# The per-feature gain folded into the transposed activations between the first network's final norm and the second block's input projection

A Trainium2 kernel in Tile, reviewed for correctness before it was run.

## The reference

~~~python
import math
import jax, jax.numpy as jnp
from jax import lax
import numpy as np
D_MODEL = 2048
BATCH = 1
SEQ = 256
DEPTH = 2
DIFF_HEADS = 8
DIFF_QK_DIM = 64
DIFF_V_DIM = 128
DIFF_WIDTH = DIFF_HEADS * DIFF_V_DIM
MLA_HEADS = 8
MLA_Q_RANK = 512
MLA_KV_RANK = 512
MLA_NOPE_DIM = 128
MLA_ROPE_DIM = 64
MLA_V_DIM = 128
MLA_WIDTH = MLA_HEADS * MLA_V_DIM
MIX_WIDTH = DIFF_WIDTH + MLA_WIDTH
IN_SIZES = (
    DIFF_HEADS * 2 * DIFF_QK_DIM,
    DIFF_HEADS * 2 * DIFF_QK_DIM,
    DIFF_WIDTH,
    DIFF_WIDTH,
    MLA_Q_RANK,
    MLA_KV_RANK,
    MLA_ROPE_DIM,
    MLA_WIDTH,
)
IN_WIDTH = sum(IN_SIZES)
ROPE_THETA = 10000.0
NUM_BUCKETS = 32
MAX_DISTANCE = 128
BLOCK_Q = 128
EPS = 1e-6
NEG_INF = -1e30
def _rms_norm(x, g):
    xf = x.astype(jnp.float32)
    y = xf * lax.rsqrt(jnp.mean(xf * xf, axis=-1, keepdims=True) + EPS)
    return (y * g.astype(jnp.float32)).astype(x.dtype)
def _rope_tables(seq):
    pos = jnp.arange(seq, dtype=jnp.float32)
    inv = 1.0 / (ROPE_THETA ** (jnp.arange(0, MLA_ROPE_DIM, 2, dtype=jnp.float32) / MLA_ROPE_DIM))
    ang = pos[:, None] * inv[None, :]
    ang = jnp.concatenate([ang, ang], axis=-1)
    return jnp.cos(ang), jnp.sin(ang)
def _apply_rope(x, cos, sin):
    half = x.shape[-1] // 2
    x1, x2 = x[..., :half], x[..., half:]
    rot = jnp.concatenate([-x2, x1], axis=-1)
    return x * cos.astype(x.dtype) + rot * sin.astype(x.dtype)
def _t5_bucket(dist):
    n = jnp.maximum(dist, 0)
    max_exact = NUM_BUCKETS // 2
    nf = jnp.maximum(n, 1).astype(jnp.float32)
    large = max_exact + (jnp.log(nf / max_exact) / math.log(MAX_DISTANCE / max_exact)
                         * (NUM_BUCKETS - max_exact)).astype(jnp.int32)
    large = jnp.minimum(large, NUM_BUCKETS - 1)
    return jnp.where(n < max_exact, n, large)
def _block_sweep(one_block, seq):
    starts = jnp.arange(seq // BLOCK_Q, dtype=jnp.int32) * BLOCK_Q
    out = lax.map(one_block, starts)
    out = jnp.moveaxis(out, 0, 1)
    b, nb, q, h, dv = out.shape
    return out.reshape(b, nb * q, h, dv)
def _diff_attention(q, k, v, lam, bias_table):
    seq = q.shape[1]
    kpos = jnp.arange(seq, dtype=jnp.int32)
    scale = DIFF_QK_DIM ** -0.5
    table = bias_table.astype(jnp.float32)
    def one_block(start):
        qb = lax.dynamic_slice_in_dim(q, start, BLOCK_Q, axis=1)
        s = jnp.einsum('bqhmd,bkhmd->bmhqk', qb, k).astype(jnp.float32) * scale
        dist = (start + jnp.arange(BLOCK_Q, dtype=jnp.int32))[:, None] - kpos[None, :]
        bias = jnp.transpose(table[_t5_bucket(dist)], (2, 0, 1))
        s = jnp.where((dist >= 0)[None, None, None], s + bias[None, None], NEG_INF)
        p = jax.nn.softmax(s, axis=-1)
        w = p[:, 0] - lam * p[:, 1]
        return jnp.einsum('bhqk,bkhd->bqhd', w.astype(v.dtype), v)
    return _block_sweep(one_block, seq)
def _mla_attention(q_nope, q_rope, k_nope, k_rope, v):
    seq = q_nope.shape[1]
    kpos = jnp.arange(seq, dtype=jnp.int32)
    scale = (MLA_NOPE_DIM + MLA_ROPE_DIM) ** -0.5
    def one_block(start):
        qn = lax.dynamic_slice_in_dim(q_nope, start, BLOCK_Q, axis=1)
        qr = lax.dynamic_slice_in_dim(q_rope, start, BLOCK_Q, axis=1)
        s = (jnp.einsum('bqhd,bkhd->bhqk', qn, k_nope)
             + jnp.einsum('bqhr,bkr->bhqk', qr, k_rope)).astype(jnp.float32) * scale
        dist = (start + jnp.arange(BLOCK_Q, dtype=jnp.int32))[:, None] - kpos[None, :]
        s = jnp.where((dist >= 0)[None, None], s, NEG_INF)
        p = jax.nn.softmax(s, axis=-1)
        return jnp.einsum('bhqk,bkhd->bqhd', p.astype(v.dtype), v)
    return _block_sweep(one_block, seq)
def first_inputs(seed: int = 0) -> dict:
    key = jax.random.key(seed)
    ks = jax.random.split(key, 12)
    f32 = jnp.float32
    x = jax.random.normal(ks[0], (BATCH, SEQ, D_MODEL), f32)
    norm_g = 1.0 + 0.02 * jax.random.normal(ks[1], (DEPTH, D_MODEL), f32)
    w_in = jax.random.normal(ks[2], (DEPTH, D_MODEL, IN_WIDTH), f32) * D_MODEL ** -0.5
    diff_lambda = 0.1 * jax.random.normal(ks[3], (DEPTH, 4, DIFF_QK_DIM), f32)
    diff_subln_g = 1.0 + 0.02 * jax.random.normal(ks[4], (DEPTH, DIFF_V_DIM), f32)
    rel_bias_table = 0.2 * jax.random.normal(ks[5], (NUM_BUCKETS, DIFF_HEADS), f32)
    mla_q_norm_g = 1.0 + 0.02 * jax.random.normal(ks[6], (DEPTH, MLA_Q_RANK), f32)
    w_uq = jax.random.normal(ks[7], (DEPTH, MLA_Q_RANK, MLA_HEADS * (MLA_NOPE_DIM + MLA_ROPE_DIM)), f32) * MLA_Q_RANK ** -0.5
    mla_kv_norm_g = 1.0 + 0.02 * jax.random.normal(ks[8], (DEPTH, MLA_KV_RANK), f32)
    w_ukv = jax.random.normal(ks[9], (DEPTH, MLA_KV_RANK, MLA_HEADS * (MLA_NOPE_DIM + MLA_V_DIM)), f32) * MLA_KV_RANK ** -0.5
    w_out = jax.random.normal(ks[10], (DEPTH, MIX_WIDTH, D_MODEL), f32) * MIX_WIDTH ** -0.5
    final_norm_g = 1.0 + 0.02 * jax.random.normal(ks[11], (D_MODEL,), f32)
    return {"x": x, "norm_g": norm_g, "w_in": w_in, "diff_lambda": diff_lambda,
            "diff_subln_g": diff_subln_g, "rel_bias_table": rel_bias_table,
            "mla_q_norm_g": mla_q_norm_g, "w_uq": w_uq, "mla_kv_norm_g": mla_kv_norm_g,
            "w_ukv": w_ukv, "w_out": w_out, "final_norm_g": final_norm_g}
def first_block(x, norm_g, w_in, diff_lambda, diff_subln_g, rel_bias_table,
              mla_q_norm_g, w_uq, mla_kv_norm_g, w_ukv, w_out, final_norm_g):
    b, seq, _ = x.shape
    cos, sin = _rope_tables(seq)
    split_points = [int(v) for v in np.cumsum(IN_SIZES)[:-1]]
    for l in range(DEPTH):
        h = _rms_norm(x, norm_g[l])
        proj = jnp.einsum('bsd,de->bse', h, w_in[l])
        q_a, k_a, v_a, z_a, c_q, c_kv, k_r, z_b = jnp.split(proj, split_points, axis=-1)
        lambda_init = 0.8 - 0.6 * math.exp(-0.3 * l)
        lp = diff_lambda[l].astype(jnp.float32)
        lam = (jnp.exp(jnp.sum(lp[0] * lp[1])) - jnp.exp(jnp.sum(lp[2] * lp[3])) + lambda_init)
        qa = q_a.reshape(b, seq, DIFF_HEADS, 2, DIFF_QK_DIM)
        ka = k_a.reshape(b, seq, DIFF_HEADS, 2, DIFF_QK_DIM)
        va = v_a.reshape(b, seq, DIFF_HEADS, DIFF_V_DIM)
        o_a = _diff_attention(qa, ka, va, lam, rel_bias_table)
        o_a = _rms_norm(o_a, diff_subln_g[l]) * (1.0 - lambda_init)
        o_a = o_a.reshape(b, seq, DIFF_WIDTH) * jax.nn.silu(z_a)
        q_b = jnp.einsum('bsr,re->bse', _rms_norm(c_q, mla_q_norm_g[l]), w_uq[l])
        q_b = q_b.reshape(b, seq, MLA_HEADS, MLA_NOPE_DIM + MLA_ROPE_DIM)
        q_nope, q_rope = q_b[..., :MLA_NOPE_DIM], q_b[..., MLA_NOPE_DIM:]
        q_rope = _apply_rope(q_rope, cos[:, None, :], sin[:, None, :])
        kv = jnp.einsum('bsr,re->bse', _rms_norm(c_kv, mla_kv_norm_g[l]), w_ukv[l])
        kv = kv.reshape(b, seq, MLA_HEADS, MLA_NOPE_DIM + MLA_V_DIM)
        k_nope, v_b = kv[..., :MLA_NOPE_DIM], kv[..., MLA_NOPE_DIM:]
        k_rope = _apply_rope(k_r, cos, sin)
        o_b = _mla_attention(q_nope, q_rope, k_nope, k_rope, v_b)
        o_b = o_b.reshape(b, seq, MLA_WIDTH) * jax.nn.silu(z_b)
        mixed = jnp.concatenate([o_a, o_b], axis=-1)
        x = x + jnp.einsum('bse,ed->bsd', mixed, w_out[l])
    return _rms_norm(x, final_norm_g)
DEPTH_2 = 1
N_MEM = 256
D_MIX = D_MODEL
D_CONV = 3 * D_MIX // 8
D_POOL = 3 * D_MIX // 8
D_XATT = D_MIX // 4
CONV_HEAD_DIM = 128
CONV_HEADS = D_CONV // CONV_HEAD_DIM
CONV_WIDTH = 3
POOL_WINDOWS = (2, 4, 8, 16)
POOL_GROUPS = len(POOL_WINDOWS)
POOL_GROUP_DIM = D_POOL // POOL_GROUPS
XATT_HEADS = 4
XATT_HEAD_DIM = D_XATT // XATT_HEADS
D_FF = ((8 * D_MODEL // 3 + 255) // 256) * 256
FFN_CONV_WIDTH = 3
D_IN = 3 * D_CONV + D_POOL + D_XATT
def rmsnorm(x, g):
    xf = x.astype(jnp.float32)
    y = xf * lax.rsqrt(jnp.mean(xf * xf, axis=-1, keepdims=True) + EPS)
    return (y * g.astype(jnp.float32)).astype(x.dtype)
def causal_dwconv(u, w):
    k = w.shape[0]
    s = u.shape[1]
    up = jnp.pad(u, ((0, 0), (k - 1, 0), (0, 0)))
    out = w[k - 1] * u
    for j in range(k - 1):
        out = out + w[j] * up[:, j:j + s]
    return out
def causal_pool_minus_self(v):
    s = v.shape[1]
    vf = v.astype(jnp.float32)
    c = jnp.pad(jnp.cumsum(vf, axis=1), ((0, 0), (1, 0), (0, 0), (0, 0)))
    t = jnp.arange(s, dtype=jnp.float32)[None, :, None]
    outs = []
    for g, k in enumerate(POOL_WINDOWS):
        cg = c[:, :, g]
        hi = cg[:, 1:]
        lo = jnp.pad(cg[:, :s + 1 - k], ((0, 0), (k - 1, 0), (0, 0)))
        cnt = jnp.minimum(t + 1.0, float(k))
        outs.append((hi - lo) / cnt - vf[:, :, g])
    return jnp.stack(outs, axis=2).astype(v.dtype)
def second_inputs(seed: int = 0) -> dict:
    key = jax.random.key(seed)
    ks = jax.random.split(key, 18)
    f32 = jnp.float32
    nrm = lambda k, shape, scale: (jax.random.normal(k, shape, f32) * scale)
    gain = lambda k, shape: 1.0 + 0.05 * jax.random.normal(k, shape, f32)
    L = DEPTH_2
    return {
        "x": jax.random.normal(ks[0], (BATCH, SEQ, D_MODEL), f32),
        "mem": jax.random.normal(ks[1], (BATCH, N_MEM, D_MODEL), f32),
        "g_mix": gain(ks[2], (L, D_MODEL)),
        "g_mem": gain(ks[3], (L, D_MODEL)),
        "w_in": nrm(ks[4], (L, D_MODEL, D_IN), D_MODEL ** -0.5),
        "conv_w": nrm(ks[5], (L, CONV_WIDTH, D_CONV), CONV_WIDTH ** -0.5),
        "pool_w": nrm(ks[6], (L, POOL_GROUPS, POOL_GROUP_DIM, POOL_GROUP_DIM), POOL_GROUP_DIM ** -0.5),
        "pool_scale": gain(ks[7], (L, D_POOL)),
        "w_kv": nrm(ks[8], (L, D_MODEL, 2 * D_XATT), D_MODEL ** -0.5),
        "w_out": nrm(ks[9], (L, D_MIX, D_MODEL), D_MIX ** -0.5),
        "g_ffn": gain(ks[10], (L, D_MODEL)),
        "w_up": nrm(ks[11], (L, D_MODEL, 2 * D_FF), D_MODEL ** -0.5),
        "ffn_conv_w": nrm(ks[12], (L, FFN_CONV_WIDTH, 2 * D_FF), FFN_CONV_WIDTH ** -0.5),
        "ffn_conv_b": nrm(ks[13], (L, 2 * D_FF), 0.01),
        "w_down": nrm(ks[14], (L, D_FF, D_MODEL), D_FF ** -0.5),
        "g_final": gain(ks[15], (D_MODEL,)),
    }
def second_block(x, mem, g_mix, g_mem, w_in, conv_w, pool_w, pool_scale, w_kv, w_out,
              g_ffn, w_up, ffn_conv_w, ffn_conv_b, w_down, g_final):
    b, s, _ = x.shape
    split_pts = [D_CONV, 2 * D_CONV, 3 * D_CONV, 3 * D_CONV + D_POOL]
    att_scale = 1.0 / math.sqrt(XATT_HEAD_DIM)
    for l in range(DEPTH_2):
        h = rmsnorm(x, g_mix[l])
        z = h @ w_in[l]
        cb, cc, cx, pv, q = jnp.split(z, split_pts, axis=-1)
        conv_out = cb * causal_dwconv(cc * cx, conv_w[l])
        pooled = causal_pool_minus_self(pv.reshape(b, s, POOL_GROUPS, POOL_GROUP_DIM))
        pool_out = jnp.einsum('bsgc,gcd->bsgd', pooled, pool_w[l]).reshape(b, s, D_POOL)
        pool_out = pool_out * pool_scale[l]
        m = rmsnorm(mem, g_mem[l])
        kv = m @ w_kv[l]
        k, v = jnp.split(kv, 2, axis=-1)
        k = k.reshape(b, N_MEM, XATT_HEADS, XATT_HEAD_DIM)
        v = v.reshape(b, N_MEM, XATT_HEADS, XATT_HEAD_DIM)
        qh = q.reshape(b, s, XATT_HEADS, XATT_HEAD_DIM)
        scores = jnp.einsum('bshd,bmhd->bhsm', qh, k).astype(jnp.float32) * att_scale
        probs = jax.nn.softmax(scores, axis=-1).astype(x.dtype)
        att = jnp.einsum('bhsm,bmhd->bshd', probs, v).reshape(b, s, D_XATT)
        mix = jnp.concatenate([conv_out, pool_out, att], axis=-1)
        x = x + mix @ w_out[l]
        h = rmsnorm(x, g_ffn[l])
        u = causal_dwconv(h @ w_up[l], ffn_conv_w[l]) + ffn_conv_b[l]
        gate, val = jnp.split(u, 2, axis=-1)
        x = x + (jax.nn.silu(gate) * val) @ w_down[l]
    return rmsnorm(x, g_final)
def setup_inputs(seed=0):
    out = dict(first_inputs(seed))
    for name, value in second_inputs(seed + 1).items():
        if name != "x":
            out[name + "_2"] = value
    return out
def reference(
    x, norm_g, w_in, diff_lambda, diff_subln_g, rel_bias_table, mla_q_norm_g, w_uq,
    mla_kv_norm_g, w_ukv, w_out, final_norm_g, mem_2, g_mix_2, g_mem_2, w_in_2, conv_w_2,
    pool_w_2, pool_scale_2, w_kv_2, w_out_2, g_ffn_2, w_up_2, ffn_conv_w_2, ffn_conv_b_2,
    w_down_2, g_final_2,
):
    x = first_block(
        x, norm_g, w_in, diff_lambda, diff_subln_g, rel_bias_table, mla_q_norm_g, w_uq,
        mla_kv_norm_g, w_ukv, w_out, final_norm_g,
    )
    return second_block(
        x, mem_2, g_mix_2, g_mem_2, w_in_2, conv_w_2, pool_w_2, pool_scale_2, w_kv_2, w_out_2,
        g_ffn_2, w_up_2, ffn_conv_w_2, ffn_conv_b_2, w_down_2, g_final_2,
    )
_drawn_inputs = setup_inputs
def setup_inputs(seed=0):
    import zlib
    import numpy as np
    out = dict(_drawn_inputs(seed))
    spreads = {}
    factors = {'diff_subln_g': 5.209,
     'mla_q_norm_g': 8.0,
     'mla_kv_norm_g': 8.0,
     'g_mem_2': 8.0,
     'ffn_conv_b_2': 22.634,
     'pool_scale_2': 7.294,
     'g_ffn_2': 4.304}
    for name, (base, spread) in spreads.items():
        noise = np.random.default_rng([zlib.crc32(name.encode()), seed]).standard_normal(out[name].shape)
        drawn = base * np.exp(spread * noise) if base else spread * noise
        out[name] = __import__('jax').numpy.asarray(drawn.astype(out[name].dtype))
    for name, factor in factors.items():
        out[name] = (out[name] * factor).astype(out[name].dtype)
    return out
~~~

## The kernel before

This version gave wrong values:

~~~text
output 0 (1, 256, 2048): relative error 5.041e-02 (under 2e-2 is asked for); farthest at (0, 205, 109): 0.192873015999794 for 0.5301099419593811
~~~

~~~python
import math
from contextlib import ExitStack
import numpy as np
import concourse.bass as bass
import concourse.tile as tile
from concourse import mybir
from concourse._compat import with_exitstack
F32 = mybir.dt.float32
F32R = mybir.dt.float32r
BF16 = mybir.dt.bfloat16
I32 = mybir.dt.int32
AF = mybir.ActivationFunctionType
ALU = mybir.AluOpType
AX = mybir.AxisListType
S = 256
D = 2048
KT = D // 128
DEPTH = 2
EPS = 1e-6
NEG = -1e30
D_FF = 5632
NU = 28
@with_exitstack
def net_kernel(ctx: ExitStack, tc: tile.TileContext, A: dict, out: bass.AP):
    nc = tc.nc
    PSUM = bass.MemoryType.PSUM
    cp = ctx.enter_context(tc.tile_pool(name="const", bufs=1))
    rawp = ctx.enter_context(tc.tile_pool(name="raw", bufs=3))
    hip = ctx.enter_context(tc.tile_pool(name="hi", bufs=3))
    lop = ctx.enter_context(tc.tile_pool(name="lo", bufs=3))
    units = ctx.enter_context(tc.tile_pool(name="units", bufs=NU))
    tp = ctx.enter_context(tc.tile_pool(name="tmp", bufs=2))
    pg = ctx.enter_context(tc.tile_pool(name="pg", bufs=4, space=PSUM))
    pss = ctx.enter_context(tc.tile_pool(name="pss", bufs=1, space=PSUM))
    pst = ctx.enter_context(tc.tile_pool(name="pst", bufs=1, space=PSUM))
    pso = ctx.enter_context(tc.tile_pool(name="pso", bufs=1, space=PSUM))
    drp = ctx.enter_context(tc.tile_pool(name="drp", bufs=1, space=bass.MemoryType.DRAM))
    V, SC, PE, GP, SY = nc.vector, nc.scalar, nc.tensor, nc.gpsimd, nc.sync
    def unit(shape, dt=F32, name="unit"):
        return units.tile(shape, dt, tag="u4", name=name)
    xin = A["x"][0].rearrange("(t p) d -> p t d", p=128)
    xdram = drp.tile([2, 4, 128, 2, 512], F32, name="xdram")
    def load_x(src, n):
        t = unit([128, 2, 512], F32, f"x{n}")
        SY.dma_start(t, src)
        return t
    x0 = [load_x(xin[:, :, n * 512:(n + 1) * 512], n) for n in range(4)]
    ident = cp.tile([128, 128], F32, name="ident")
    SC.dma_start(ident, A["ident"])
    vecs = [
        ("norm_g", A["norm_g"], 32), ("gf", A["final_norm_g"], 16), ("g_mix", A["g_mix_2"], 16),
        ("g_mem", A["g_mem_2"], 16), ("g_ffn", A["g_ffn_2"], 16), ("qg", A["mla_q_norm_g"], 8),
        ("kvg", A["mla_kv_norm_g"], 8), ("psc", A["pool_scale_2"], 6), ("sub", A["diff_subln_g"], 2),
    ]
    vec2 = [("cw", A["conv_w_2"], 18), ("fw", A["ffn_conv_w_2"], 264), ("fb", A["ffn_conv_b_2"], 88)]
    def flat_rows(ap):
        n = len(ap.shape)
        if n == 1:
            f = ap
        elif n == 2:
            f = ap.rearrange("a b -> (a b)")
        else:
            f = ap.rearrange("a b c -> (a b c)")
        return f.rearrange("(r p) -> r p", p=128)
    cols = {}
    def load_cols(group, name, total, q):
        dst = cp.tile([128, total], F32, name=name)
        base = 0
        parts = []
        for key, ap, n in group:
            cols[key] = dst[:, base:base + n]
            parts.append((base, n, flat_rows(ap)))
            base += n
        for b0 in range(0, total, 128):
            n0 = min(128, total - b0)
            st = tp.tile([128, 128], F32, tag="stage", name=f"{name}_s")
            for base, n, rows in parts:
                lo, hi = max(base, b0), min(base + n, b0 + n0)
                if lo < hi:
                    q.dma_start(st[lo - b0:hi - b0, :], rows[lo - base:hi - base, :])
            pt = pst.tile([128, 128], F32, tag="t", name=f"{name}_t")
            PE.transpose(pt[:, 0:n0], st[0:n0, :], ident[0:n0, 0:n0])
            V.tensor_copy(dst[:, b0:b0 + n0], pt[:, 0:n0])
    load_cols(vecs, "gains", 120, SC)
    def rsqrt(v, n, name):
        y = tp.tile([128, n], F32, tag=f"rs_y{n}", name=f"{name}_y")
        t = tp.tile([128, n], F32, tag=f"rs_t{n}", name=f"{name}_t")
        V.tensor_scalar(y.bitcast(I32), v.bitcast(I32), -0.5, 1597463007.0, ALU.mult, ALU.add)
        for _ in range(3):
            V.tensor_tensor(t, y, y, ALU.mult)
            V.scalar_tensor_tensor(t, t, -0.5, v, ALU.mult, ALU.mult)
            V.scalar_tensor_tensor(y, t, 1.5, y, ALU.add, ALU.mult)
        return y
    def mean_eps(ssq, dim, n, name):
        v = tp.tile([128, n], F32, tag=f"rs_v{n}", name=f"{name}_v")
        V.tensor_scalar(v, ssq, 1.0 / dim, EPS, ALU.mult, ALU.add)
        return v
    def square_sum(src, acc):
        j = tp.tile([128, 512], BF16, tag="junk", name="junk")
        SC.activation(j[:, 0:src.shape[-1]], src, AF.Square, accum_out=acc)
    def split(hi, lo, src, g=None):
        if g is None:
            SC.copy(hi, src)
            V.tensor_tensor(lo, src, hi.bitcast(F32), ALU.subtract)
        else:
            SC.activation(hi, src, AF.Copy, scale=g)
            V.scalar_tensor_tensor(lo, src, g, hi.bitcast(F32), ALU.mult, ALU.subtract)
    def norm_rows(ssq4, dim, name):
        s2 = tp.tile([128, 2], F32, tag="ssq2", name=f"{name}_s2")
        V.tensor_reduce(s2, ssq4, AX.X, ALU.add)
        return rsqrt(mean_eps(s2, dim, 2, name), 2, name)
    def keep(src, n, name):
        k = cp.tile([128, n], F32, name=name)
        V.tensor_copy(k, src)
        return k
    ones = cp.tile([128, 128], F32, name="ones")
    V.memset(ones, 1.0)
    def bcast(col, name):
        p = pst.tile([128, 256], F32, tag="t", name=f"{name}_p")
        for t in range(2):
            dg = tp.tile([128, 128], F32, tag="stage", name=f"{name}_d")
            V.tensor_scalar(dg, ident, col[:, t:t + 1], None, ALU.mult)
            PE.matmul(p[:, t * 128:(t + 1) * 128], ones, dg, start=True, stop=True)
        r = cp.tile([128, 256], F32, name=name)
        V.tensor_copy(r, p)
        return r
    def load_w(view, k0, nk, ncols):
        raw = rawp.tile([128, nk, ncols], F32, tag="raw", name="raw")
        SY.dma_start(raw, view[:, k0:k0 + nk, :])
        items = []
        step = max(1, min(nk, 1024 // ncols))
        for j in range(0, nk, step):
            m = min(step, nk - j)
            hi = hip.tile([128, m, ncols], F32R, tag="hi", name="hi")
            lo = lop.tile([128, m, ncols], F32R, tag="lo", name="lo")
            SC.copy(hi, raw[:, j:j + m, :])
            V.tensor_tensor(lo, raw[:, j:j + m, :], hi.bitcast(F32), ALU.subtract)
            items.append([(k0 + j + i, hi[:, i, :], lo[:, i, :]) for i in range(m)])
        return items
    class GemmA:
        def __init__(self, nkt, ncols, name="ga"):
            self.n = 3 * nkt
            self.w = ncols
            self.p = [pg.tile([128, 512], F32, tag="g", name=f"{name}{t}") for t in range(2)]
            self.c = [0, 0]
        def feed(self, items, act):
            for t in range(2):
                for kt, hi, lo in items:
                    a = act(kt)
                    ah = a[:, 0, t * 128:(t + 1) * 128]
                    al = a[:, 1, t * 128:(t + 1) * 128]
                    for l, r in ((ah, hi), (al, hi), (ah, lo)):
                        PE.matmul(self.p[t][:, 0:self.w], l, r,
                                  start=self.c[t] == 0, stop=self.c[t] == self.n - 1)
                        self.c[t] += 1
        def res(self, t):
            return self.p[t][:, 0:self.w]
    class GemmB:
        def __init__(self, nkt, nblk, name="gb"):
            self.n = 2 * nkt
            self.p = [pg.tile([128, 512], F32, tag="g", name=f"{name}{b}") for b in range(nblk)]
            self.c = [0] * nblk
        def feed(self, items, act, bcols=None):
            for b in range(len(self.p)):
                for kt, hi, lo in items:
                    a = act(kt)
                    sl = slice(b * 128, (b + 1) * 128) if bcols is None else bcols(b)
                    PE.matmul(self.p[b], hi[:, sl], a.rearrange("p a t -> p (a t)"),
                              start=self.c[b] == 0, stop=False)
                    self.c[b] += 2
                    PE.matmul(self.p[b][:, 0:256], lo[:, sl], a[:, 0, :],
                              start=False, stop=self.c[b] == self.n)
        def evac(self, b, dst, mul=None):
            t = tp.tile([128, 256], F32, tag="ev_t", name="ev_t", bufs=2)
            SC.copy(t, self.p[b][:, 256:512])
            if mul is None:
                V.tensor_tensor(dst, self.p[b][:, 0:256], t, ALU.add)
            else:
                s = tp.tile([128, 256], F32, tag="ev_s", name="ev_s", bufs=2)
                V.tensor_tensor(s, self.p[b][:, 0:256], t, ALU.add)
                V.tensor_tensor(dst, s, mul, ALU.mult)
    def runA(view, ncols, act, nkt=KT):
        g = GemmA(nkt, ncols)
        nk = min(nkt, 4)
        for k0 in range(0, nkt, nk):
            for it in load_w(view, k0, nk, ncols):
                g.feed(it, act)
        return g
    def runB(view, ncols, act, nkt=KT):
        g = GemmB(nkt, ncols // 128)
        for k0 in range(0, nkt, 4):
            for it in load_w(view, k0, 4, ncols):
                g.feed(it, act)
        return g
    def tilesel(tiles):
        return lambda kt: tiles[kt // 2][:, kt % 2]
    tr_flip = [0]
    def transpose_chunk(src, gcol, name):
        dst = [unit([128, 2, 2, 256], F32R, f"{name}_{j}") for j in range(2)]
        tr_flip[0] ^= 1
        if tr_flip[0]:
            big = pss.tile([128, 2, 512], F32, tag="s", name=f"{name}_ps")
            banks = [big[:, 0, :], big[:, 1, :]]
        else:
            banks = [pst.tile([128, 512], F32, tag="t", name=f"{name}_pt"),
                     pso.tile([128, 512], F32, tag="o", name=f"{name}_po")]
        for k in range(4):
            b = banks[k // 2][:, (k % 2) * 256:(k % 2) * 256 + 256]
            for t in range(2):
                PE.transpose(b[:, t * 128:(t + 1) * 128], src[:, t, k * 128:(k + 1) * 128], ident)
            d = dst[k // 2][:, k % 2]
            split(d[:, 0, :], d[:, 1, :], b, gcol[:, k:k + 1])
        return dst
    ssq = [cp.tile([128, 2, 4], F32, name=f"ssq{i}") for i in range(DEPTH + 3)]
    H = []
    for n in range(4):
        H += transpose_chunk(x0[n], cols["norm_g"][:, n * 4:n * 4 + 4], f"h0_{n}")
        for t in range(2):
            square_sum(x0[n][:, t, :], ssq[0][:, t, n:n + 1])
    rstd0 = norm_rows(ssq[0], D, "n0")
    tri = cp.tile([128, 256], F32, name="tri")
    SC.dma_start(tri, A["tri"])
    cos = cp.tile([128, 2, 64], F32, name="cos")
    SC.dma_start(cos, A["cos"].rearrange("(t p) d -> p t d", p=128))
    sin = cp.tile([128, 2, 64], F32, name="sin")
    SC.dma_start(sin, A["sin"].rearrange("(t p) d -> p t d", p=128))
    lamt = unit([128, 4, 2, 64], F32, "lamt")
    SC.dma_start(lamt.rearrange("p a b d -> p (a b d)"),
                 A["diff_lambda"].rearrange("l f d -> (l f d)").unsqueeze(0).to_broadcast([128, 512]))
    lprod = tp.tile([128, 4, 64], F32, tag="ev_t", name="lprod")
    V.tensor_tensor(lprod, lamt[:, :, 0, :], lamt[:, :, 1, :], ALU.mult)
    lsum = cp.tile([128, 4], F32, name="lsum")
    V.tensor_reduce(lsum, lprod, AX.X, ALU.add)
    SC.activation(lsum, lsum, AF.Exp)
    nlam = cp.tile([128, 2], F32, name="nlam")
    subg = cp.tile([128, 2], F32, name="subg")
    for l in range(DEPTH):
        li = 0.8 - 0.6 * math.exp(-0.3 * l)
        V.tensor_tensor(nlam[:, l:l + 1], lsum[:, 2 * l + 1:2 * l + 2], lsum[:, 2 * l:2 * l + 1], ALU.subtract)
        V.tensor_scalar(nlam[:, l:l + 1], nlam[:, l:l + 1], li, None, ALU.subtract)
        V.tensor_scalar(subg[:, l:l + 1], cols["sub"][:, l:l + 1], 1.0 - li, None, ALU.mult)
    onehot = tp.tile([64, 384], F32, tag="pT", name="onehot")
    SC.dma_start(onehot[0:33, :], A["onehot"])
    tabb = unit([64, 8, 128], F32, "tabb")
    tab = tp.tile([32, 8], F32, tag="tab", name="tab", bufs=1)
    SC.dma_start(tab, A["rel_bias_table"])
    V.memset(tabb[32:33], 1.0)
    V.tensor_copy(tabb[0:32], tab.unsqueeze(2).to_broadcast([32, 8, 128]))
    skew = drp.tile([128, 8, 384], F32, name="skew")
    for h in range(8):
        p = pso.tile([128, 384], F32, tag="o", name="rb_p")
        PE.matmul(p, tabb[0:33, h, :], onehot[0:33, :], start=True, stop=True)
        rb = tp.tile([128, 384], F32, tag="pT", name="rb")
        SC.copy(rb, p)
        SC.dma_start(skew[:, h, :], rb)
    T = [unit([128, 4, 256], F32, f"T{i}") for i in range(2)]
    base = skew[:, :, :]
    for i in range(2):
        skv = bass.AP(tensor=base.tensor, offset=base.offset + 127 + i * 4 * 384,
                      ap=[[8 * 384 - 1, 128], [384, 4], [1, 256]])
        SC.dma_start(T[i], skv)
    BLK = ((0, 256), (256, 384))
    def soft_exp(e, scale, mx, sums, extra=None):
        nmx = tp.tile([128, 4], F32, tag="nmx", name="nmx", bufs=2)
        V.tensor_scalar(nmx, mx, -scale, None, ALU.mult)
        for a in range(2):
            for qi, (c0, c1) in enumerate(BLK):
                i = a * 2 + qi
                SC.activation(e[:, a, c0:c1], e[:, a, c0:c1], AF.Exp, bias=nmx[:, i:i + 1], scale=scale,
                              accum_out=sums[:, i:i + 1])
    def add_max(e, s, masks, mx):
        for a in range(2):
            for qi, (c0, c1) in enumerate(BLK):
                i = a * 2 + qi
                m = masks[:, 0:256] if qi == 0 else masks[:, 128:256]
                V.tensor_tensor_reduce(e[:, a, c0:c1], s[:, a, c0:c1], m, 1.0, -3.0e38, ALU.add, ALU.max,
                                       mx[:, i:i + 1])
    def probs_T(e):
        pt = pst.tile([128, 384], F32, tag="t", name="pt")
        for j in range(3):
            PE.transpose(pt[:, j * 128:(j + 1) * 128], e[:, j * 128:(j + 1) * 128], ident)
        pT = tp.tile([128, 384], F32, tag="pT", name="pT")
        SC.copy(pT, pt)
        return pT
    def pv(o, pT, v, h):
        vs = slice(h * 128, (h + 1) * 128)
        PE.matmul(o[:, 0, :], pT[:, 256:384], v[:, 0, vs], start=True, stop=True)
        PE.matmul(o[:, 1, :], pT[:, 0:128], v[:, 0, vs], start=True, stop=False)
        PE.matmul(o[:, 1, :], pT[:, 128:256], v[:, 1, vs], start=False, stop=True)
    QI = (1, 0)
    def mix_to_T(mixed, dst, g=None):
        pt = pst.tile([128, 256], F32, tag="t", name="mixt")
        for t in range(2):
            PE.transpose(pt[:, t * 128:(t + 1) * 128], mixed[:, t, :], ident)
        split(dst[:, 0, :], dst[:, 1, :], pt, g)
    def rope(dst, src, t, nh):
        tmp = tp.tile([128, 4, 64], F32, tag="ev_t", name="rp")
        cb = cos[:, t, :].unsqueeze(1).to_broadcast([128, nh, 64])
        s0 = sin[:, t, 0:32].unsqueeze(1).to_broadcast([128, nh, 32])
        s1 = sin[:, t, 32:64].unsqueeze(1).to_broadcast([128, nh, 32])
        V.tensor_tensor(tmp[:, 0:nh, 0:32], src[:, :, 32:64], s0, ALU.mult)
        V.tensor_tensor(tmp[:, 0:nh, 32:64], src[:, :, 0:32], s1, ALU.mult)
        V.tensor_tensor(dst, src, cb, ALU.mult)
        V.tensor_tensor(dst, dst, tmp[:, 0:nh, :], ALU.add)
    kv2 = [None]
    def bcast_row(row, name):
        ts_ = []
        for i in range(2):
            t = unit([128, 1024], F32, f"{name}{i}")
            SC.dma_start(t, row[i * 1024:(i + 1) * 1024].unsqueeze(0).to_broadcast([128, 1024]))
            ts_.append(t)
        return lambda n: ts_[n // 2][:, (n % 2) * 512:(n % 2 + 1) * 512]
    def mem_path():
        mt = []
        msq = cp.tile([128, 2, 4], F32, name="msq")
        mv = A["mem_2"][0].rearrange("(t p) d -> p t d", p=128)
        for n in range(4):
            ch = load_x(mv[:, :, n * 512:(n + 1) * 512], n)
            for t in range(2):
                square_sum(ch[:, t, :], msq[:, t, n:n + 1])
            mt += (transpose_chunk(ch, cols["g_mem"][:, n * 4:n * 4 + 4], f"mt{n}"))
        rm = keep(norm_rows(msq, D, "nm"), 2, "rm")
        Rm = bcast(rm, "Rmem")
        wv = A["w_kv_2"][0].rearrange("(k p) c -> p k c", p=128)
        res = [unit([128, 4, 256], F32, "kx"), unit([128, 2, 512], F32, "vx")]
        g = runB(wv[:, :, 0:512], 512, tilesel(mt))
        for b in range(4):
            g.evac(b, res[0][:, b, :], Rm)
        g = runA(wv[:, :, 512:1024], 512, tilesel(mt))
        for t in range(2):
            SC.activation(res[1][:, t, :], g.res(t), AF.Copy, scale=rm[:, t:t + 1])
        kv2[0] = res
    gfm = cp.tile([128, 16], F32, name="gfm")
    V.tensor_tensor(gfm, cols["gf"], cols["g_mix"], ALU.mult)
    rstd = keep(rstd0, 2, "rstd_0")
    for l in range(DEPTH):
        w = A["w_in"][l].rearrange("(k p) c -> p k c", p=128)
        act = tilesel(H)
        def ev_scaled(g, dst):
            for t in range(2):
                SC.activation(dst(t), g.res(t), AF.Copy, scale=rstd[:, t:t + 1])
        cT = []
        for key, c0 in (("qg", 4096), ("kvg", 4608)):
            g = runA(w[:, :, c0:c0 + 512], 512, act)
            ct = unit([128, 2, 512], F32, "ct")
            ev_scaled(g, lambda t: ct[:, t, :])
            cs = tp.tile([128, 2, 1], F32, tag="cs", name="cs")
            for t in range(2):
                square_sum(ct[:, t, :], cs[:, t, :])
            rc = rsqrt(mean_eps(cs[:, :, 0], 512, 2, "nc"), 2, "nc")
            for t in range(2):
                V.tensor_scalar(ct[:, t, :], ct[:, t, :], rc[:, t:t + 1], None, ALU.mult)
            cT.append(transpose_chunk(ct, cols[key][:, l * 4:l * 4 + 4], f"c_{key}"))
        zb = [unit([128, 2, 512], F32, f"zb{i}") for i in range(2)]
        kr = tp.tile([128, 2, 2, 64], F32, tag="kr", name="kr", bufs=1)
        for c0, n in ((5120, 384), (5504, 352), (5856, 352)):
            g = runA(w[:, :, c0:c0 + n], n, act)
            off = 64 if c0 == 5120 else 0
            zo = c0 + off - 5184
            for t in range(2):
                for i in range(2):
                    a0, a1 = max(zo, i * 512), min(zo + n - off, (i + 1) * 512)
                    if a0 < a1:
                        SC.activation(zb[i][:, t, a0 - i * 512:a1 - i * 512], g.res(t)[:, a0 - zo + off:a1 - zo + off],
                                      AF.Copy, scale=rstd[:, t:t + 1])
                if off:
                    SC.activation(kr[:, t, 1, :], g.res(t)[:, 0:64], AF.Copy, scale=rstd[:, t:t + 1])
                    rope(kr[:, t, 0:1, :], kr[:, t, 1:2, :], t, 1)
                    V.tensor_copy(kr[:, t, 1, :], kr[:, t, 0, :])
        for i in range(2):
            SC.activation(zb[i], zb[i], AF.Silu)
        krT = tp.tile([128, 256], F32, tag="krT", name="krT", bufs=1)
        pt = pst.tile([128, 256], F32, tag="t", name="krt")
        for t in range(2):
            PE.transpose(pt[:, t * 128:(t + 1) * 128], kr[:, t].rearrange("p a d -> p (a d)"), ident)
        V.tensor_copy(krT, pt)
        qrT = unit([128, 4, 256], F32, "qrT")
        qnT, knT, vb = [], [], []
        wq = A["w_uq"][l].rearrange("(k p) c -> p k c", p=128)
        wk = A["w_ukv"][l].rearrange("(k p) c -> p k c", p=128)
        for hg in range(2):
            cq = tilesel(cT[0])
            qnT.append(unit([128, 4, 256], F32, f"qnT{hg}"))
            its = []
            for k0 in (0, 2):
                its += load_w(wq[:, :, hg * 768:(hg + 1) * 768], k0, 2, 768)
            gb = GemmB(4, 4)
            sp = pss.tile([128, 2, 512], F32, tag="s", name="qr_ps")
            for i, it in enumerate(its):
                gb.feed(it, cq, lambda b: slice(b * 192, b * 192 + 128))
                kt, hi, lo = it[0]
                for t in range(2):
                    ah, al = cq(kt)[:, 0, t * 128:(t + 1) * 128], cq(kt)[:, 1, t * 128:(t + 1) * 128]
                    for j, (l_, r_) in enumerate(((ah, hi), (al, hi), (ah, lo))):
                        PE.matmul(sp[:, t, 0:256], l_, r_.rearrange("p (h d) -> p h d", d=192)[:, :, 128:192],
                                  start=i == 0 and j == 0, stop=i == len(its) - 1 and j == 2)
            for b in range(4):
                gb.evac(b, qnT[hg][:, b, :])
            qr = tp.tile([128, 2, 4, 64], F32, tag="qr", name="qr", bufs=1)
            for t in range(2):
                rope(qr[:, t], sp[:, t, 0:256].rearrange("p (h d) -> p h d", d=64), t, 4)
            pt = pst.tile([128, 2, 256], F32, tag="t", name="qrt")
            for pr in range(2):
                for t in range(2):
                    PE.transpose(pt[:, pr, t * 128:(t + 1) * 128],
                                 qr[:, t, 2 * pr:2 * pr + 2, :].rearrange("p h d -> p (h d)"), ident)
            SC.copy(qrT[:, hg * 2:hg * 2 + 2, :], pt)
        for hg in range(2):
            ck = tilesel(cT[1])
            knT.append(unit([128, 4, 256], F32, f"knT{hg}"))
            vb.append(unit([128, 2, 512], F32, f"vb{hg}"))
            gb = GemmB(4, 4)
            sp = pss.tile([128, 2, 512], F32, tag="s", name="vb_ps")
            n_ = [0, 0]
            for k0 in (0, 2):
                for it in load_w(wk[:, :, hg * 1024:(hg + 1) * 1024], k0, 2, 1024):
                    gb.feed(it, ck, lambda b: slice(b * 256, b * 256 + 128))
                    for kt, hi, lo in it:
                        for t in range(2):
                            ah, al = ck(kt)[:, 0, t * 128:(t + 1) * 128], ck(kt)[:, 1, t * 128:(t + 1) * 128]
                            for l_, r_ in ((ah, hi), (al, hi), (ah, lo)):
                                PE.matmul(sp[:, t, :], l_, r_.rearrange("p (h d) -> p h d", d=256)[:, :, 128:256],
                                          start=n_[t] == 0, stop=n_[t] == 11)
                                n_[t] += 1
            for b in range(4):
                gb.evac(b, knT[hg][:, b, :])
            for t in range(2):
                SC.copy(vb[hg][:, t, :], sp[:, t, :])
        M = [None] * 8
        for hp in range(4):
            s = pss.tile([128, 2, 512], F32, tag="s", name="s_b")
            M[4 + hp] = unit([128, 2, 2, 256], F32R, f"mix{4 + hp}")
            hg = hp // 2
            for a in range(2):
                h = 2 * hp + a
                rs = slice(a * 64, (a + 1) * 64)
                for (c0, c1), q0, kn in ((BLK[0], 128, 256), (BLK[1], 0, 128)):
                    PE.matmul(s[:, a, c0:c1], qnT[hg][:, h % 4, q0:q0 + 128], knT[hg][:, h % 4, 0:kn],
                              start=True, stop=False)
                    PE.matmul(s[:, a, c0:c1], qrT[rs, hp, q0:q0 + 128], krT[rs, 0:kn], start=False, stop=True)
            e = tp.tile([128, 2, 384], F32, tag="e", name="e_b")
            mx = tp.tile([128, 4], F32, tag="mx", name="mx")
            sums = tp.tile([128, 4], F32, tag="sums", name="sums")
            add_max(e, s, tri, mx)
            soft_exp(e, 192.0 ** -0.5, mx, sums)
            r = tp.tile([128, 4], F32, tag="rr", name="rr")
            V.reciprocal(r, sums)
            o = pso.tile([128, 2, 2, 128], F32, tag="o", name="o_b")
            for a in range(2):
                h = 2 * hp + a
                pv(o[:, a], probs_T(e[:, a, :]), vb[hg], h % 4)
                mixed = tp.tile([128, 2, 128], F32, tag="mixed", name="mixed")
                for t in range(2):
                    i = a * 2 + QI[t]
                    V.scalar_tensor_tensor(mixed[:, t, :], o[:, a, t, :], r[:, i:i + 1],
                                           zb[hg][:, t, (h % 4) * 128:(h % 4 + 1) * 128], ALU.mult, ALU.mult)
                mix_to_T(mixed, M[4 + hp][:, a])
        va = [unit([128, 2, 512], F32, f"va{i}") for i in range(2)]
        za = [unit([128, 2, 512], F32, f"za{i}") for i in range(2)]
        for dst, c0 in ((va, 2048), (za, 3072)):
            for n in range(2):
                g = runA(w[:, :, c0 + n * 512:c0 + (n + 1) * 512], 512, act)
                ev_scaled(g, lambda t: dst[n][:, t, :])
        for i in range(2):
            SC.activation(za[i], za[i], AF.Silu)
        R = bcast(rstd, f"R{l}")
        R8 = cp.tile([128, 256], F32, name=f"R8_{l}")
        V.tensor_scalar(R8, R, 0.125, None, ALU.mult)
        for hg in range(2):
            qa = unit([128, 4, 256], F32, f"qa{hg}")
            ka = unit([128, 4, 256], F32, f"ka{hg}")
            for dst, c0, mul in ((qa, 0, R8), (ka, 1024, R)):
                g = runB(w[:, :, c0 + hg * 512:c0 + (hg + 1) * 512], 512, act)
                for b in range(4):
                    g.evac(b, dst[:, b, :], mul)
            oa = unit([128, 4, 2, 128], F32, "oa")
            osq = tp.tile([128, 8], F32, tag="osq", name="osq")
            for hh in range(4):
                s = pss.tile([128, 2, 512], F32, tag="s", name="s_a")
                for (c0, c1), q0, kn in ((BLK[0], 128, 256), (BLK[1], 0, 128)):
                    for a in range(2):
                        rs = slice(a * 64, (a + 1) * 64)
                        PE.matmul(s[:, a, c0:c1], qa[rs, hh, q0:q0 + 128], ka[rs, hh, 0:kn], start=True, stop=True)
                e = tp.tile([128, 2, 384], F32, tag="e", name="e_a")
                mx = tp.tile([128, 4], F32, tag="mx", name="mx")
                sums = tp.tile([128, 4], F32, tag="sums", name="sums")
                add_max(e, s, T[hg][:, hh, :], mx)
                soft_exp(e, 1.0, mx, sums)
                r = tp.tile([128, 4], F32, tag="rr", name="rr")
                V.reciprocal(r, sums)
                c1_ = tp.tile([128, 2], F32, tag="c1", name="c1")
                V.scalar_tensor_tensor(c1_, sums[:, 0:2], nlam[:, l:l + 1], r[:, 2:4], ALU.mult, ALU.mult)
                for qi, (c0, c1) in enumerate(BLK):
                    V.scalar_tensor_tensor(e[:, 0, c0:c1], e[:, 1, c0:c1], c1_[:, qi:qi + 1], e[:, 0, c0:c1],
                                           ALU.mult, ALU.add)
                o = pso.tile([128, 2, 128], F32, tag="o", name="o_a")
                pv(o, probs_T(e[:, 0, :]), va[hg], hh)
                for t in range(2):
                    i = QI[t]
                    SC.activation(oa[:, hh, t, :], o[:, t, :], AF.Copy, scale=r[:, i:i + 1])
                    square_sum(oa[:, hh, t, :], osq[:, hh * 2 + t:hh * 2 + t + 1])
            ro = rsqrt(mean_eps(osq, 128, 8, "no"), 8, "no")
            for hh in range(4):
                if hh % 2 == 0:
                    M[hg * 2 + hh // 2] = unit([128, 2, 2, 256], F32R, f"mix{hg * 2 + hh // 2}")
                mixed = tp.tile([128, 2, 128], F32, tag="mixed", name="mixed")
                for t in range(2):
                    V.scalar_tensor_tensor(mixed[:, t, :], oa[:, hh, t, :], ro[:, hh * 2 + t:hh * 2 + t + 1],
                                           za[hg][:, t, hh * 128:(hh + 1) * 128], ALU.mult, ALU.mult)
                mix_to_T(mixed, M[hg * 2 + hh // 2][:, hh % 2], subg[:, l:l + 1])
        if l == 0:
            mem_path()
        wo = A["w_out"][l].rearrange("(k p) c -> p k c", p=128)
        mact = tilesel(M)
        last = l == DEPTH - 1
        if last:
            gfb = bcast_row(A["final_norm_g"], "gfb")
            ssx = ssq[DEPTH + 1]
        Hn = []
        for pair in range(2):
            gs = [GemmA(KT, 512) for _ in range(2)]
            for ks in ((8, 12, 0), (4,)):
                for i in range(2):
                    n = pair * 2 + i
                    for k0 in ks:
                        for it in load_w(wo[:, :, n * 512:(n + 1) * 512], k0, 4, 512):
                            gs[i].feed(it, mact)
                    if ks == (4,):
                        x = load_x(xin[:, :, n * 512:(n + 1) * 512] if l == 0 else xdram[(l + 1) % 2, n], n)
                        for t in range(2):
                            V.tensor_tensor(x[:, t, :], x[:, t, :], gs[i].res(t), ALU.add)
                            square_sum(x[:, t, :], ssq[l + 1][:, t, n:n + 1])
                            if last:
                                V.tensor_tensor(x[:, t, :], x[:, t, :], gfb(n), ALU.mult)
                                square_sum(x[:, t, :], ssx[:, t, n:n + 1])
                        SY.dma_start(xdram[l % 2, n], x)
                        gv = (gfm if last else cols["norm_g"][:, 16 * (l + 1):16 * (l + 2)])[:, n * 4:n * 4 + 4]
                        Hn += transpose_chunk(x, gv, f"h{l + 1}_{n}")
        H = Hn
        rstd = keep(norm_rows(ssq[l + 1], D, f"n{l + 1}"), 2, f"rstd_{l + 1}")
    s2 = tp.tile([128, 2], F32, tag="ssq2", name="s2x")
    V.tensor_reduce(s2, ssq[DEPTH + 1], AX.X, ALU.add)
    V.tensor_tensor(s2, s2, rstd, ALU.mult)
    V.tensor_tensor(s2, s2, rstd, ALU.mult)
    rm2 = rsqrt(mean_eps(s2, D, 2, "nx"), 2, "nx")
    rx = cp.tile([128, 2], F32, name="rx")
    V.tensor_tensor(rx, rm2, rstd, ALU.mult)
    RX = bcast(rx, "RX")
    load_cols(vec2, "cols2", 370, SC)
    ivc = unit([128, 4, 256], F32, "ivc")
    SC.dma_start(ivc.rearrange("p a t -> p (a t)"),
                 A["invcnt"].rearrange("a t -> (a t)").unsqueeze(0).to_broadcast([128, 1024]))
    pwa = unit([128, 4, 192], F32, "pwa")
    pwb = unit([128, 4, 192], F32, "pwb")
    pw = A["pool_w_2"][0]
    for gi in range(4):
        if gi % 2 == 0:
            SC.dma_start(pwa[:, gi, :], pw[gi, 0:128, :])
            SC.dma_start(pwb[0:64, gi, :], pw[gi, 128:192, :])
        else:
            SC.dma_start(pwb[64:128, gi, :], pw[gi, 0:64, :])
            SC.dma_start(pwa[:, gi, :], pw[gi, 64:192, :])
    M2 = [None] * 8
    def m2(kt):
        if M2[kt // 2] is None:
            M2[kt // 2] = unit([128, 2, 2, 256], F32R, f"mixb{kt // 2}")
        return M2[kt // 2][:, kt % 2]
    act = tilesel(H)
    w = A["w_in_2"][0].rearrange("(k p) c -> p k c", p=128)
    att_scale = 1.0 / math.sqrt(128.0)
    kvr = kv2[0]
    def pool_block(g, b, blk):
        WN = 272
        bufs = [tp.tile([128, WN], F32, tag=f"pl{i}", name=f"pl{i}", bufs=1) for i in range(2)]
        vv = tp.tile([128, WN], F32, tag="plv", name="plv", bufs=1)
        GP.memset(vv[:, 0:16], 0.0)
        g.evac(b, vv[:, 16:272], RX)
        po = pooled(blk)
        cur = vv
        gis = {0: (0, 0), 1: (0, 1), 2: (1, 1), 3: (2, 2), 4: (2, 3), 5: (3, 3)}[blk]
        for step in range(4):
            need = [i for i in range(2) if gis[i] >= step]
            if not need:
                break
            p0, p1 = (0, 128) if len(need) == 2 else (64, 128)
            sh = 1 << step
            nxt = bufs[step % 2]
            lo = 2 * sh - 1
            V.tensor_tensor(nxt[p0:p1, lo:WN], cur[p0:p1, lo:WN], cur[p0:p1, lo - sh:WN - sh], ALU.add)
            done = [i for i in range(2) if gis[i] == step]
            if done:
                q0, q1 = (0, 128) if len(done) == 2 else ((0, 64) if done[0] == 0 else (64, 128))
                V.tensor_tensor(po[q0:q1], nxt[q0:q1, 16:WN], ivc[q0:q1, step, :], ALU.mult)
                V.tensor_tensor(po[q0:q1], po[q0:q1], vv[q0:q1, 16:WN], ALU.subtract)
            cur = nxt
    def pool_out():
        for blk in range(6):
            p = pso.tile([128, 256], F32, tag="o", name="pl_o")
            base = 3 * (blk // 3)
            pieces = {0: ((0, 0, 128, 0),), 1: ((0, 128, 192, 0), (1, 0, 64, 64)), 2: ((1, 64, 192, 0),)}[blk % 3]
            for go, d0, d1, r0 in pieces:
                gi = 2 * (blk // 3) + go
                m = d1 - d0
                dst = p[r0:r0 + m, :]
                if go == 0:
                    ks = ((pwa[:, gi, d0:d1], pooled(base)),
                          (pwb[0:64, gi, d0:d1], pooled(base + 1)[0:64]))
                else:
                    ks = ((pwb[64:128, gi, d0:d1], pooled(base + 1)[64:128]),
                          (pwa[:, gi, d0:d1], pooled(base + 2)))
                for i, (l_, r_) in enumerate(ks):
                    PE.matmul(dst, l_, r_, start=i == 0, stop=i == 1)
            kt = 6 + blk
            split(m2(kt)[:, 0, :], m2(kt)[:, 1, :], p, cols["psc"][:, blk:blk + 1])
    g = runB(w[:, :, 3072:3584], 512, act)
    qx = unit([128, 4, 256], F32, "qx")
    for b in range(4):
        g.evac(b, qx[:, b, :], RX)
    for h in range(4):
        s = pss.tile([128, 2, 512], F32, tag="s", name="s_x")
        for t in range(2):
            PE.matmul(s[:, t, 0:256], qx[:, h, t * 128:(t + 1) * 128], kvr[0][:, h, :],
                      start=True, stop=True)
        mx = tp.tile([128, 2], F32, tag="mx2", name="mx2")
        V.tensor_reduce(mx, s[:, :, 0:256], AX.X, ALU.max)
        V.tensor_scalar(mx, mx, -att_scale, None, ALU.mult)
        e = tp.tile([128, 2, 256], F32, tag="e", name="e_x")
        sums = tp.tile([128, 2], F32, tag="sums2", name="sums2")
        for t in range(2):
            SC.activation(e[:, t, :], s[:, t, 0:256], AF.Exp, bias=mx[:, t:t + 1], scale=att_scale,
                          accum_out=sums[:, t:t + 1])
        V.reciprocal(sums, sums)
        for t in range(2):
            V.tensor_scalar(e[:, t, :], e[:, t, :], sums[:, t:t + 1], None, ALU.mult)
        pt = pst.tile([128, 2, 256], F32, tag="t", name="pt_x")
        for mt_ in range(2):
            for t in range(2):
                PE.transpose(pt[:, mt_, t * 128:(t + 1) * 128], e[:, t, mt_ * 128:(mt_ + 1) * 128], ident)
        pT = tp.tile([128, 2, 256], F32, tag="e", name="pT_x")
        SC.copy(pT, pt)
        o = pso.tile([128, 256], F32, tag="o", name="o_x")
        for mt_ in range(2):
            PE.matmul(o, kvr[1][:, mt_, h * 128:(h + 1) * 128], pT[:, mt_, :],
                      start=mt_ == 0, stop=mt_ == 1)
        split(m2(12 + h)[:, 0, :], m2(12 + h)[:, 1, :], o)
    pol = [unit([128, 3, 256], F32, f"pooled{i}") for i in range(2)]
    def pooled(blk):
        return pol[blk // 3][:, blk % 3, :]
    zc = [unit([128, 4, 256], F32, f"zc{i}") for i in range(5)]
    def zcol(blk):
        return zc[blk // 4][:, blk % 4, :]
    fl = cols["cw"]
    def conv_block(i):
        u = tp.tile([128, 258], F32, tag="u0", name="cu")
        GP.memset(u[:, 0:2], 0.0)
        V.tensor_tensor(u[:, 2:258], zcol(6 + i), zcol(12 + i), ALU.mult)
        a = tp.tile([128, 256], F32, tag="a0", name="ca")
        SC.activation(a, u[:, 2:258], AF.Copy, scale=fl[:, 12 + i:13 + i])
        V.scalar_tensor_tensor(a, u[:, 1:257], fl[:, 6 + i:7 + i], a, ALU.mult, ALU.add)
        V.scalar_tensor_tensor(a, u[:, 0:256], fl[:, i:i + 1], a, ALU.mult, ALU.add)
        V.tensor_tensor(a, a, zcol(i), ALU.mult)
        split(m2(i)[:, 0, :], m2(i)[:, 1, :], a)
    for ch in (5, 4, 0, 1, 2, 3):
        g = runB(w[:, :, ch * 512:(ch + 1) * 512], 512, act)
        for b in range(4):
            blk = ch * 4 + b
            if blk >= 18:
                pool_block(g, b, blk - 18)
            else:
                g.evac(b, zcol(blk), RX)
        if ch == 4:
            pool_out()
    for i in range(6):
        conv_block(i)
    wo = A["w_out_2"][0].rearrange("(k p) c -> p k c", p=128)
    H = []
    for n in range(4):
        g = GemmA(KT, 512)
        for k0 in (12, 8, 4, 0):
            for it in load_w(wo[:, :, n * 512:(n + 1) * 512], k0, 4, 512):
                g.feed(it, m2)
        x = load_x(xdram[(DEPTH - 1) % 2, n], n)
        for t in range(2):
            V.scalar_tensor_tensor(x[:, t, :], x[:, t, :], rstd[:, t:t + 1], g.res(t), ALU.mult, ALU.add)
            square_sum(x[:, t, :], ssq[DEPTH + 2][:, t, n:n + 1])
        SY.dma_start(xdram[DEPTH % 2, n], x)
        H += transpose_chunk(x, cols["g_ffn"][:, n * 4:n * 4 + 4], f"hf_{n}")
    rf = keep(norm_rows(ssq[DEPTH + 2], D, "nf"), 2, "rf")
    RF = bcast(rf, "RF")
    act = tilesel(H)
    wu = A["w_up_2"][0].rearrange("(k p) c -> p k c", p=128)
    wd = A["w_down_2"][0].rearrange("(k p) c -> p k c", p=128)
    fw, fb = cols["fw"], cols["fb"]
    fsq = cp.tile([128, 2, 4], F32, name="fsq")
    ov = out[0].rearrange("(t p) d -> p t d", p=128)
    def ffn_conv(g, b, blk, dst):
        u = tp.tile([128, 258], F32, tag="u0", name="fu")
        GP.memset(u[:, 0:2], 0.0)
        g.evac(b, u[:, 2:258], RF)
        SC.activation(dst, u[:, 2:258], AF.Identity, scale=fw[:, 176 + blk:177 + blk], bias=fb[:, blk:blk + 1])
        V.scalar_tensor_tensor(dst, u[:, 1:257], fw[:, 88 + blk:89 + blk], dst, ALU.mult, ALU.add)
        V.scalar_tensor_tensor(dst, u[:, 0:256], fw[:, blk:blk + 1], dst, ALU.mult, ALU.add)
    groups = ((0, 6), (6, 11))
    for gi, (c0, c1) in enumerate(groups):
        GT = []
        for c in range(c0, c1):
            gt = [unit([128, 2, 2, 256], F32R, f"gt{c}_{j}") for j in range(2)]
            sg = unit([128, 4, 256], F32, "sg")
            g = runB(wu[:, :, c * 512:(c + 1) * 512], 512, act)
            for b in range(4):
                ffn_conv(g, b, c * 4 + b, sg[:, b, :])
                SC.activation(sg[:, b, :], sg[:, b, :], AF.Silu)
            g = runB(wu[:, :, D_FF + c * 512:D_FF + (c + 1) * 512], 512, act)
            for b in range(4):
                a = tp.tile([128, 256], F32, tag="a0", name="fa")
                ffn_conv(g, b, 44 + c * 4 + b, a)
                V.tensor_tensor(a, a, sg[:, b, :], ALU.mult)
                split(gt[b // 2][:, b % 2, 0, :], gt[b // 2][:, b % 2, 1, :], a)
            GT += gt
        ga = lambda kt: GT[kt // 2 - 2 * c0][:, kt % 2]
        final = gi == len(groups) - 1
        if final:
            gfin = bcast_row(A["g_final_2"], "gfin")
            xs = []
        for n in range(4):
            g = GemmA(4 * (c1 - c0), 512)
            for k0 in range(4 * c0, 4 * c1, 4):
                for it in load_w(wd[:, :, n * 512:(n + 1) * 512], k0, 4, 512):
                    g.feed(it, ga)
            x = load_x(xdram[(DEPTH + gi) % 2, n], n)
            for t in range(2):
                V.tensor_tensor(x[:, t, :], x[:, t, :], g.res(t), ALU.add)
                if final:
                    square_sum(x[:, t, :], fsq[:, t, n:n + 1])
                    V.tensor_tensor(x[:, t, :], x[:, t, :], gfin(n), ALU.mult)
            if final:
                xs.append(x)
            else:
                SY.dma_start(xdram[(DEPTH + gi + 1) % 2, n], x)
    ro = norm_rows(fsq, D, "nl")
    for n in range(4):
        x = xs[n]
        V.tensor_scalar(x[:, 0, :], x[:, 0, :], ro[:, 0:1], None, ALU.mult)
        SC.activation(x[:, 1, :], x[:, 1, :], AF.Copy, scale=ro[:, 1:2])
        SY.dma_start(ov[:, :, n * 512:(n + 1) * 512], x)
_INS = [
    "x", "norm_g", "w_in", "diff_lambda", "diff_subln_g", "rel_bias_table", "mla_q_norm_g", "w_uq",
    "mla_kv_norm_g", "w_ukv", "w_out", "final_norm_g", "mem_2", "g_mix_2", "g_mem_2", "w_in_2", "conv_w_2",
    "pool_w_2", "pool_scale_2", "w_kv_2", "w_out_2", "g_ffn_2", "w_up_2", "ffn_conv_w_2", "ffn_conv_b_2",
    "w_down_2", "g_final_2",
]
def _constants():
    f = np.float32
    c = {"ident": np.eye(128, dtype=f)}
    tri = np.zeros((128, 256), f)
    tri[:, 128:] = np.where(np.arange(128)[:, None] >= np.arange(128)[None, :], f(0), f(NEG))
    c["tri"] = tri
    pos = np.arange(S, dtype=f)
    inv = (f(1.0) / (f(10000.0) ** (np.arange(0, 64, 2, dtype=f) / f(64)))).astype(f)
    ang = pos[:, None] * inv[None, :]
    ang = np.concatenate([ang, ang], axis=-1).astype(f)
    c["cos"] = np.cos(ang).astype(f)
    sin = np.sin(ang).astype(f)
    sin[:, :32] = -sin[:, :32]
    c["sin"] = sin
    dist = 255 - np.arange(384)
    n = np.maximum(dist, 0)
    nf = np.maximum(n, 1).astype(f)
    large = 16 + (np.log(nf / f(16)) / f(math.log(8.0)) * f(16)).astype(np.int32)
    bucket = np.where(n < 16, n, np.minimum(large, 31))
    oh = np.zeros((33, 384), f)
    for i in range(384):
        if dist[i] >= 0:
            oh[bucket[i], i] = 1.0
        else:
            oh[32, i] = NEG
    c["onehot"] = oh
    t = np.arange(S, dtype=f)
    c["invcnt"] = np.stack([f(1.0) / np.minimum(t + f(1), f(k)) for k in (2, 4, 8, 16)]).astype(f)
    return c
def kernel(**inputs):
    import concourse.bacc as _bacc
    from concourse.bass_utils import run_bass_kernel_spmd as _run
    nc = _bacc.Bacc("TRN2", target_bir_lowering=False, num_devices=1)
    arrays, aps = {}, {}
    src = {name: np.ascontiguousarray(inputs[name]) for name in _INS}
    src.update(_constants())
    for name, a in src.items():
        arrays[f"in_{name}_dram"] = a
        aps[name] = nc.dram_tensor(f"in_{name}_dram", a.shape, mybir.dt.from_np(a.dtype), kind="ExternalInput").ap()
    out = nc.dram_tensor("out_0_dram", (1, S, D), F32, kind="ExternalOutput").ap()
    with tile.TileContext(nc) as tc:
        net_kernel(tc, aps, out)
    r = _run(nc, [arrays], core_ids=[0])
    return r.results[0]["out_0_dram"]
~~~

## The change

Between the two blocks the kernel keeps the residual as the unnormalised stream times `final_norm_g`, and defers both row scales to `rstd` and `rx`. The transposed activations for the second block's `w_in_2` need one more column gain, which is applied while each chunk is split into F32R high and low parts. The change uses the `g_mix` columns directly for that gain and drops the precomputed product tile `gfm`.

~~~diff
--- before.py
+++ after.py
@@ -329,10 +329,8 @@
         g = runA(wv[:, :, 512:1024], 512, tilesel(mt))
         for t in range(2):
             SC.activation(res[1][:, t, :], g.res(t), AF.Copy, scale=rm[:, t:t + 1])
         kv2[0] = res
-    gfm = cp.tile([128, 16], F32, name="gfm")
-    V.tensor_tensor(gfm, cols["gf"], cols["g_mix"], ALU.mult)
     rstd = keep(rstd0, 2, "rstd_0")
     for l in range(DEPTH):
         w = A["w_in"][l].rearrange("(k p) c -> p k c", p=128)
         act = tilesel(H)
@@ -533,9 +531,9 @@
                             if last:
                                 V.tensor_tensor(x[:, t, :], x[:, t, :], gfb(n), ALU.mult)
                                 square_sum(x[:, t, :], ssx[:, t, n:n + 1])
                         SY.dma_start(xdram[l % 2, n], x)
-                        gv = (gfm if last else cols["norm_g"][:, 16 * (l + 1):16 * (l + 2)])[:, n * 4:n * 4 + 4]
+                        gv = (cols["g_mix"] if last else cols["norm_g"][:, 16 * (l + 1):16 * (l + 2)])[:, n * 4:n * 4 + 4]
                         Hn += transpose_chunk(x, gv, f"h{l + 1}_{n}")
         H = Hn
         rstd = keep(norm_rows(ssq[l + 1], D, f"n{l + 1}"), 2, f"rstd_{l + 1}")
     s2 = tp.tile([128, 2], F32, tag="ssq2", name="s2x")
~~~

## The check

The check is the build for the chip, then a run in the instruction-level simulator with its race detector on. The run must end, and the outputs must be finite and agree with the reference within bounds. The ways it can end:

A. it passes
B. a data race: two accesses to the same memory (SBUF, PSUM or DRAM) that nothing orders, a PSUM bank conflict among them
C. a semaphore race: a wait that different increments can meet, or an increment or clear that is not ordered with a wait and can change what the wait sees
D. deadlock or hang: instructions wait on each other for ever, whether the build finds the cycle, the simulator stops, or the run times out
E. NaN or inf turns up in an output or on the way
F. wrong values: finite, but they differ from the reference by more than the check allows
G. a read of memory that was never written or still holds another tile's data, or an access out of bounds
H. the build refuses the kernel: no space, an operand or instruction that the hardware rules do not allow, or a check of the builder such as low-precision accumulation
I. the chip stops the program with an error

## The review, before the run

**The changed path.** On the last trip of `for l in range(DEPTH)`, `x` is first summed with the projection, then squared into `ssq[2]`. Next comes `V.tensor_tensor(x[:, t, :], x[:, t, :], gfb(n), ALU.mult)`, then a square into `ssx = ssq[3]`, the store to `xdram[1, n]`, and `transpose_chunk(x, gv, ...)`. The transposed tile therefore already carries `final_norm_g`.

The reference needs h = (x·rstd·gf)·rm2·g_mix. The row part is `rx = rm2 * rstd`, applied through `RX` at every `evac`. What is left for the column gain is g_mix alone, which is the new `gv`. The old `gfm` applied gf twice.

**Does that explain 5.04e-2?** gf is 1 + 0.02·noise, so h was off by about 2%.
- Memory keys carry gain 8, so the cross-attention scores have spread near 8 and moved by about 0.16.
- That shifts the softmax visibly on values also scaled by 8. Pool output with its 7.3 scale adds about 2%.
- This leaves roughly 3% in the residual. The gate-times-value product with `g_ffn` near 4.3 raises it to about 4–5%.

The size matches, and the farthest element looks like spread noise, not a lost block.

**Row scales.** `s2` is the sum of (x·gf)², times `rstd` twice, then `mean_eps(s2, D, ...)`. This is mean(y²)+eps exactly. The residual reload reads `xdram[(DEPTH - 1) % 2, n]` (x·gf) and multiplies by `rstd`, which gives y. Safe.

**Indexing of `gv`.** The conditional is parenthesised before the slice. `cols["g_mix"]` is 16 columns wide (48 to 63 of `gains`), and `n*4:n*4+4` covers four 128-blocks. Safe.

**Leftover users of `gfm`.** Only the removed line read it. `cols["gf"]` stays loaded and unused, which is harmless.

**Ordering.** `gains` is written once, before the loop, and Tile tracks the read in `split`. `ssq[0..4]` has five tiles, used as 0, 1, 2, 3 (ssx) and 4. `xdram` halves alternate: write 0, read 0/write 1, read 1/write 0, read 0/write 1, read 1. One DRAM tile carries these dependencies.

**Slots and banks.** No `units`, `tmp` or PSUM allocation changed. PSUM is 4 (`pg`) + 2 (`pss`) + 1 + 1 = 8 banks. Two `GemmA` per pair need exactly the four `pg` slots. The const pool shrinks by 64 bytes per partition.

**PSUM groups.** `GemmA` issues 3·nkt matmuls per half and stops at `n - 1`. `GemmB` starts on the whole bank, adds `lo` into columns 0:256, and stops when `c == 2*nkt`. Counts close for nkt = 4 and 16, and for the FFN `GemmA` with 24 and 20.

**Other values, in case a second fault hid behind the first.**
- Bias skew: `T` reads column 127−p+c, so dist = 128+p−c. Correct for both `BLK` entries.
- Lambda: `nlam` = −lam. `c1_` = nlam·sum0/sum1, then the row factor 1/sum0. Correct.
- MLA: 192- and 256-column strides, the duplicated `krT` halves and the sign-folded sine match the reference.
- Column cuts 5120/5504/5856 to 6208 cover k_r and z_b.
- Pool: `gis` and `pieces` match 192-channel groups over 128-row blocks. The 16 zero columns cover window 16.
- FFN: tap rows at 0/88/176 and `ga` offset `2 * c0` are right.
- Numerics: the high/low split drops only lo·lo, and three Newton steps follow the integer seed. Both are far under 2e-2.

**Uninitialised reads.** `tabb[0:33]`, `onehot[0:33]`, the pads of `u` and `vv`, and `pwb` halves are all written before use.

**Least trust.** The hand-built access pattern on `skew` and the tight `NU = 28` deserve the least trust. Both are unchanged, and the earlier version built and ran to a finite comparison with them. Removing one early vector instruction could reorder the schedule slightly, but not the first-write order of any recycled tag.

Chances: A 93%, B 1%, C 0.5%, D 1%, E 0.5%, F 3%, G 0.5%, H 0.3%, I 0.2%.

Forecast: A

## The result

The version passed the check.

## Why

The earlier run and the diff together decide most of this. The version before ran to the end and gave finite values with a relative error of 5.041e-02. The version after differs only in the column gain `gv` and in dropping `gfm`, and it passes.

**Column gain.** On the last layer the code runs `V.tensor_tensor(x[:, t, :], x[:, t, :], gfb(n), ALU.mult)` before `Hn += transpose_chunk(x, gv, f"h{l + 1}_{n}")`. The transposed data already holds `final_norm_g`. With `gv` cut from `cols["g_mix"]`, each feature gets gf·g_mix, as the reference asks. The old product tile made it gf²·g_mix. gf is drawn as 1 + 0.02·noise, so the error was a per-feature factor of about 2%, and no row scale could remove it.

**Row scale.** `s2` starts from the sum over (x·gf)² in `ssq[DEPTH + 1]` and is multiplied by `rstd` twice. `mean_eps` then gives the second norm's variance plus eps, and `rx` becomes `rm2 * rstd`. None of this included `g_mix`, so the change needs no partner edit here.

**Order around the in-place multiply.** `square_sum(x[:, t, :], ssq[l + 1][:, t, n:n + 1])` stands before the multiply, and the `ssx` sum, the store and the transpose stand after it. These are reads and writes of one tile, so Tile keeps that order. Moving the transpose above the multiply would have left out gf, an error of about the same size as the old one (not run).

**Residual.** The projection of the second block reloads `xdram[(DEPTH - 1) % 2, n]` and multiplies by `rstd[:, t:t + 1]`. With DEPTH = 2 this is half 1, which the last layer wrote with `xdram[l % 2, n]`. It holds x·gf, so the product is the first block's output. That path was already right and is untouched.

**Indices.** `vecs` puts 32 columns of `norm_g` and 16 of `gf` ahead of `g_mix`, so `g_mix` is columns 48 to 63. The slice `n * 4:n * 4 + 4` is applied to the parenthesised conditional, so the last layer reads four `g_mix` columns per chunk. Without those parentheses, only the `norm_g` branch would be sliced. All four chunks would then use `g_mix` columns 0 to 3 (not run).

**Resources.** No `units`, `tmp` or PSUM request changed. Each pair of `GemmA` objects still takes the four `pg` slots, and the pools sum to eight banks. The removed vector instruction had no reader other than the replaced expression.

**Not settled.** The error after the change is not printed, only that it is within bounds. The step-by-step estimate from 2% to 5% is plausible but was not measured. A pass also says little about very small slips. Taking the first row sum after the gf multiply, for instance, would shift the residual's row scale by only about 1e-3 by estimate (not run), so the code order, not the check, is what vouches for it.

## On a chip

A pass leaves open how the F32R high and low parts round on silicon, since nothing shown gives float32r's precision there, and the split relies on it. The skill page "PSUM — Partial Sum Buffer" says a second PSUM input to a VectorE instruction reads as zeros; `evac` avoids that in code by first copying one half with `SC.copy(t, self.p[b][:, 256:512])`. Nothing shown is a run on a chip.

## The review in hindsight

The forecast was right. The deciding step was following `x` in code order: "The transposed tile therefore already carries `final_norm_g`." The review then split the reference formula into a row part, `rx`, and a column part, which leaves g_mix alone. It also checked that the residual reload wants the gf factor, so the fix could not break the other reader of the same data.

It also asked whether the old error had the size that a doubled gf would give, and looked for a second fault behind the first. That is what justified a high chance for a pass after a failing version.

The size estimate is the softest part. "This leaves roughly 3% in the residual" is stated without working, and neither run measures that intermediate. The verdict on the gain did not depend on it, because the algebra alone shows both that the old gain was wrong and that the new one is right; that no second fault remained rested on the rest of the reading.

## What to carry to other kernels

When a norm's gain is folded into stored data, list every reader of that data and write down which row and column factors each copy already holds. A gain applied both in place and again in a later scale can give finite values that are off by a per-feature factor; here the output's relative error was 5.041e-02 from gains about 2% away from one. When a fix follows a failing run, check that the removed fault could account for the reported error, and still read the rest for a second one.
